# A change to a kernel

A Trainium2 kernel in raw Bass. Each change is traced through the code before it is run; then its result is given, and at the end why.

## The inputs

From the reference program:

~~~python
D_MODEL = 1024
BATCH = 1
SEQ = 256
DEPTH = 2
DEC_BATCH = 1
DEC_SEQ = 32
PAST_LEN = 256
CHUNK = 64
Q_BLOCK = 128
N_A_LAYERS = DEPTH // 2
N_B_LAYERS = DEPTH - N_A_LAYERS
MLA_HEADS = 12
QK_NOPE_DIM = 64
QK_ROPE_DIM = 32
V_HEAD_DIM = 64
Q_LORA = 384
KV_LORA = 256
ROPE_BASE = 10000.0
DIFF_HEADS = 6
DIFF_DIM = 64
MEM_LEN = 256
MEM_HEADS = 4
MEM_DIM = 64
MEM_WIDTH = MEM_HEADS * MEM_DIM
MAIN_WIDTH = MLA_HEADS * V_HEAD_DIM
MIX_WIDTH = MAIN_WIDTH + MEM_WIDTH
A_IN = Q_LORA + KV_LORA + QK_ROPE_DIM + MEM_WIDTH
B_Q = DIFF_HEADS * 2 * DIFF_DIM
B_IN = B_Q + MEM_WIDTH
B_V = DIFF_HEADS * 2 * DIFF_DIM
NUM_BUCKETS = 32
MAX_DISTANCE = 128
N_EXPERTS = 16
N_GROUPS = 4
EXPERTS_PER_GROUP = N_EXPERTS // N_GROUPS
TOP_K = 2
D_EXPERT = 512
DN_ALPHA = (2 * DEPTH) ** 0.25
DN_BETA = (8 * DEPTH) ** -0.25
EPS = 1e-6
kernel_name = 'yoco_mla_diffattn_grouped_moe_stream_step'
~~~

The reference program's inputs, by name, type and shape:

~~~text
x_prompt: float32 [1, 256, 1024]
x_sample: float32 [1, 32, 1024]
cache_mla_ckv: float32 [1, 1, 256, 256]
cache_mla_kpe: float32 [1, 1, 256, 32]
cache_diff_k: float32 [1, 256, 6, 2, 64]
cache_diff_v: float32 [1, 256, 6, 128]
cache_mem_k: float32 [2, 1, 256, 4, 64]
cache_mem_v: float32 [2, 1, 256, 4, 64]
mem_prompt: float32 [1, 256, 1024]
w_in_a: float32 [1, 1024, 928]
q_norm_g: float32 [1, 384]
kv_norm_g: float32 [1, 256]
w_uq: float32 [1, 384, 1152]
w_ukv: float32 [1, 256, 1536]
w_in_b: float32 [1, 1024, 1024]
w_kv_shared: float32 [1024, 1536]
lambda_q1: float32 [1, 64]
lambda_k1: float32 [1, 64]
lambda_q2: float32 [1, 64]
lambda_k2: float32 [1, 64]
diff_norm_g: float32 [1, 128]
rel_bias: float32 [32, 6]
w_mem_kv: float32 [2, 1024, 512]
w_out: float32 [2, 1024, 1024]
ln1_g: float32 [2, 1024]
ln1_b: float32 [2, 1024]
ln2_g: float32 [2, 1024]
ln2_b: float32 [2, 1024]
router_w: float32 [1024, 16]
router_bias: float32 [16]
expert_w_gate: float32 [2, 16, 1024, 512]
expert_w_up: float32 [2, 16, 1024, 512]
expert_w_down: float32 [2, 16, 512, 1024]
~~~

## The kernel

This version passes the check below. Parts that the changes do not touch are left out, as marked.

~~~python
import math
from contextlib import ExitStack
import numpy as np
import concourse.bass as bass
from concourse import mybir
F32 = mybir.dt.float32
I32 = mybir.dt.int32
U32 = mybir.dt.uint32
ALU = mybir.AluOpType
ACT = mybir.ActivationFunctionType
AX = mybir.AxisListType
D = 1024
SEQ, DEC, PAST, MEM = 256, 32, 256, 256
NT = SEQ + DEC
NK = SEQ + PAST + DEC
DEPTH = 2
CHUNK = 64
P = 128
KC = D // P
AH, NOPE, ROPE, VD = 12, 64, 32, 64
QKD = NOPE + ROPE
QL, KVL = 384, 256
BH, BD = 6, 64
BQ = BH * 2 * BD
MH, MD = 4, 64
MW = MH * MD
MAIN = AH * VD
A_IN = QL + KVL + ROPE + MW
NE, NG, EPG, FE = 16, 4, 4, 512
CAP = 64
PASSES = -(-NT // CAP)
PACK = 2 * NT
XGW = PACK + CAP
ROWS = NE * CAP
ALPHA = (2 * DEPTH) ** 0.25
EPS = 1e-6
MASKED = -1e30
LAM_INIT = 0.8 - 0.6 * math.exp(-0.3 * 1)
TOKS = [(0, P), (P, P), (2 * P, DEC)]
KEYS = [(0, P), (P, P), (2 * P, P), (3 * P, P), (4 * P, DEC)]
SAMPLE_KEY = SEQ
NSK = PAST + DEC
BIAS_D0 = SEQ + DEC - 1
BIAS_W = BIAS_D0 + P
BIAS_ROWS = P + 2
CONST = {}
_at = 0
for _name, _n in (("ident", P), ("ones", P), ("tri", P), ("cosq", NT), ("sinq", NT), ("rot", ROPE),
                  ("cost", 3 * 16), ("sint", 3 * 16), ("iota", PACK), ("rowbase", NE), ("tri4", EPG * EPG)):
    CONST[_name] = (_at, _n)
    _at += _n
CONST_W = _at
def shape_constants():
    c = np.zeros((P, CONST_W), np.float32)
    def put(name, rows, value):
        a, n = CONST[name]
        c[rows, a:a + n] = value
# ... lines 58 to 71 left out
    put("rot", slice(NOPE, QKD), rot)
    ct, st = np.zeros((3, P, half), np.float32), np.zeros((3, P, half), np.float32)
    for t, (a, n) in enumerate(TOKS):
        ct[t, :n], st[t, :n] = cos[a:a + n], sin[a:a + n]
    put("cost", slice(None), ct.transpose(1, 0, 2).reshape(P, -1))
    put("sint", slice(None), st.transpose(1, 0, 2).reshape(P, -1))
    put("iota", slice(None), np.arange(PACK))
    put("rowbase", slice(None), np.arange(NE) * CAP)
    put("tri4", slice(None), np.tril(np.ones((EPG, EPG)), -1).reshape(-1))
    d = np.arange(BIAS_W) - BIAS_D0
    n = np.abs(d)
    large = 8 + sum((n >= edge).astype(int) for edge in (12, 16, 23, 32, 46, 64, 91))
    bucket = np.where(d > 0, 16, 0) + np.where(n < 8, n, large)
    return c, (bucket[None, :] == np.arange(32)[:, None]).astype(np.float32)
def encoder_step(nc, ins, outs):
    ctx = ExitStack()
    with ctx:
        def sem(name):
            return ctx.enter_context(nc.semaphore(name))
        ARENA = 52900
        arena = ctx.enter_context(nc.sbuf_tensor("arena", [P, ARENA], F32))
        class Region:
            def __init__(self, start, end=ARENA):
                self.at, self.end = start, end
            def cut(self, *dims):
                n = int(np.prod(dims))
                v = arena[:, self.at:self.at + n]
                self.at += n
                assert self.at <= self.end, (self.at, self.end)
                if len(dims) == 2:
                    v = v.rearrange("p (a b) -> p a b", a=dims[0])
                elif len(dims) == 3:
                    v = v.rearrange("p (a b c) -> p a b c", a=dims[0], b=dims[1])
                return v
        SLOT = 4096
        base = Region(0)
        ring = [base.cut(SLOT) for _ in range(6)]
        x_tok = base.cut(3, D)
# ... lines 110 to 127 left out
        flag = ctx.enter_context(nc.sbuf_tensor("flag", [1, 1], I32))
        starts = ctx.enter_context(nc.sbuf_tensor("starts", [1, PASSES * NE], I32))
        out_row = ctx.enter_context(nc.sbuf_tensor("out_row", [P, 2 * 3], U32))
        def cst(name, rows=slice(0, P)):
            a, n = CONST[name]
            return const[rows, a:a + n]
        ident, ones, tri = cst("ident"), cst("ones"), cst("tri")
        Z = base.at
# ... lines 136 to 177 left out
        mem_raw1 = prob1_t[:, :, :].rearrange("p a b -> p (a b)").rearrange("p (s t w) -> p s t w", s=2, t=2)
        sq_tmp = Region(zk).cut(3, MAIN)
        head_ss = Region(zk + 3 * MAIN).cut(3, BH)
        zt = Region(ckv_at, ckv_at + 2 * NK)
        rel_tab, onehot, bias_row = zt.cut(BH), zt.cut(BIAS_W), zt.cut(BIAS_W)
        zm = Region(Z + 3 * D + 2 * D)
        xg_all = zm.cut(KC, XGW)
        pick = zm.cut(3, PACK)
        back = Region(Z + 5 * D).cut(2, 3, D)
        zm.at = max(zm.at, Z + 5 * D + 6 * D)
        xg = zm.cut(2, KC, CAP)
        hid = zm.cut(2, 256)
        hid_t = zm.cut(2, 2, P)
        y_out = zm.cut(2, 512)
        zr = Region(Z)
        act = zr.cut(2, 256)
# ... lines 194 to 217 left out
        bank = [ctx.enter_context(nc.psum_tensor(f"bank{i}", [P, 512], F32)) for i in range(8)]
        bias_dram = nc.dram_tensor("bias_rows", (BH, BIAS_ROWS, BIAS_W), F32, kind="Internal").ap()
        y_dram = nc.dram_tensor("expert_rows", (PASSES * ROWS, D), F32, kind="Internal").ap()
# ... lines 221 to 230 left out
        proj_ready = sem("proj_ready")
# ... lines 232 to 239 left out
        o_ready = sem("o_ready"); o_copied = sem("o_copied")
        lam_sum = sem("lam_sum"); lam_exp = sem("lam_exp")
        ss_ready = sem("ss_ready"); ss_root = sem("ss_root"); mix_ready = sem("mix_ready")
        var_ready = sem("var_ready"); var_root = sem("var_root"); ln_done = sem("ln_done")
        r_expd = sem("r_expd"); sel_ready = sem("sel_ready")
        pick_ready = sem("pick_ready"); starts_ready = sem("starts_ready")
        xg_ready = [sem(f"xg_ready{j}") for j in range(2)]
        gu_ready = [sem(f"gu_ready{j}") for j in range(2)]
        sig_ready = [sem(f"sig_ready{j}") for j in range(2)]
        h_ready = [sem(f"h_ready{j}") for j in range(2)]
        ht_ready = [sem(f"ht_ready{j}") for j in range(2)]
        ht_copied = [sem(f"ht_copied{j}") for j in range(2)]
        y_ready = [sem(f"y_ready{j}") for j in range(2)]
        y_copied = [sem(f"y_copied{j}") for j in range(2)]
        y_stored = [sem(f"y_stored{j}") for j in range(2)]
        dve_moe = sem("dve_moe")
        back_in = [sem(f"back_in{t}") for t in range(3)]
        OV = ("ov_w", "ov_xg", "ov_gu", "ov_sig", "ov_h", "ov_ht", "ov_htc", "ov_y", "ov_yc", "ov_st", "ov_dve")
        ov = [{n: sem(f"{n}_{l}") for n in OV} for l in range(DEPTH)]
        out_mem = sem("out_mem"); out_kv = sem("out_kv"); out_dk = sem("out_dk"); out_y = sem("out_y")
        RING0, RING = 5, 3
        stages = [
            ("bias", "v"), ("memx", "av" * 2), ("memkv", "av" * 2), ("x0", "vavav"), ("memt0", "av"),
            ("ckv", "aaa"), ("cq", "aaa"), ("qm", "av"), ("cqss", "a"), ("ckvt", "vav"), ("kpet", "vv"),
            ("v0", "av" * 5),
            ("kq0", "av" * 4 + "av" * 4), ("kq1", "av" * 4 + "av" * 4), ("kq2", "av" * 4 + "av" * 4),
            ("mixt0", "avava"), ("out0", "v" * 6), ("x1", "avava"), ("logit0", "a"), ("rank0", "v"), ("pack0", "av" * 8),
            ("x2", "avava"),
            ("kvs", "av" * 4 + "a"), ("qd", "av" * 4), ("kt1", "vavavav"), ("memt1", "av"),
            ("mixt1", "avava"), ("out1", "v" * 6), ("x3", "avava"), ("logit1", "a"), ("rank1", "v"), ("pack1", "av" * 8),
        ]
        job0, order = {}, ""
        for name, who in stages:
            job0[name] = len(order)
            order += who
        def emptied(n):
            return evac[order[n]], order[:n + 1].count(order[n])
        def ring_bank(n):
            return bank[RING0 + n % RING]
        def mine(name, who):
            a = job0[name]
            s = dict(stages)[name]
            return [(k, a + k) for k in range(len(s)) if s[k] == who]
        def job_end(name):
            return job0[name] + len(dict(stages)[name])
        steps = [[("mp", h) for h in range(MH)] + [("ms", 0)]
# ... lines 286 to 288 left out
        SEGS = {"mp": [(0, 256), (256, 512)], "ap": [(0, 128), (128, 384)], "dp": [(0, 128), (128, 384)]}
        BLOCKS = {"mp": [(0, 0, 0), (0, 1, 128), (1, 0, 256), (1, 1, 384)],
                  "ap": [(0, 0, 0), (1, 0, 128), (1, 1, 256)], "dp": [(0, 0, 0), (1, 0, 128), (1, 1, 256)]}
        NS = [len(s) for s in steps]
        def s_bank(n, m=0):
            return bank[((0, 1, 4), (5, 6, 7))[m][n % 3]]
        T_LAG, O_LAG = 2, 3
# ... lines 296 to 305 left out
        def wait_if(eng, s, value):
            if not isinstance(value, int) or value > 0:
                eng.wait_ge(s, value)
        class Own:
            def __init__(self, eng, own):
                self.eng, self.own, self.n, self.last = eng, own, {}, None
            def __call__(self, ins, s=None):
                s = self.own if s is None else s
                self.n[s.name] = self.n.get(s.name, 0) + 1
                ins.then_inc(s, 1)
                self.last = (s, self.n[s.name])
            def settle(self):
                self.eng.wait_ge(*self.last)
# ... lines 319 to 341 left out
            def half_loads(name, src, after):
                sp.wait_ge(proj_ready, job_end(after))
                v = src.rearrange("(p k) f -> p k f", k=KC)
                for i in range(2):
                    sp.dma_start(w_out[i], v[:, 4 * i:4 * i + 4, :]).then_inc(w_in[name], 16)
            def load_up(l, e, j, s):
                for u, name in enumerate(("expert_w_gate", "expert_w_up")):
                    src = ins[name][l][bass.ds(e, 1)].rearrange("o (p k) f -> (o p) k f", k=KC)
                    sp.dma_start(gu[j][:, u], src).then_inc(s, 16)
            def load_down(l, e, j, s):
                src = ins["expert_w_down"][l].rearrange("e (h p c) n -> e p h c n", h=2, c=2)
                for h in range(2):
                    sp.dma_start(dn[j][:, h], src[bass.ds(e, 1), :, h].rearrange("o p c n -> (o p) c n")).then_inc(s, 16)
            def experts(l, before_up0, before_down, before_up1):
                sp.wait_ge(proj_ready, job_end(before_up0))
                load_up(l, 0, 0, gu_in[0])
                sp.wait_ge(proj_ready, job_end(before_down))
                load_down(l, 0, 0, dn_in[0])
                load_down(l, 1, 1, dn_in[1])
                sp.wait_ge(proj_ready, job_end(before_up1))
                load_up(l, 1, 1, gu_in[1])
                with sp.Fori(1, NE // 2) as i:
                    for j in range(2):
                        sp.wait_ge(gu_ready[j], i + 8 * l)
                        load_up(l, 2 * i + j, j, gu_in[j])
                        sp.wait_ge(y_ready[j], i + 8 * l)
                        load_down(l, 2 * i + j, j, dn_in[j])
                sp.wait_ge(starts_ready, l + 1)
                more = sp.value_load(flag[0:1, 0:1], min_val=0, max_val=1)
                sp.wait_ge(y_ready[0], 8 * (l + 1))
                with sp.If(more > 0):
                    load_up(l, 0, 0, ov[l]["ov_w"])
                    load_down(l, 0, 0, ov[l]["ov_w"])
                    with sp.Fori(1, NE) as e:
                        sp.wait_ge(ov[l]["ov_y"], (PASSES - 1) * e)
                        load_up(l, e, 0, ov[l]["ov_w"])
                        load_down(l, e, 0, ov[l]["ov_w"])
                    sp.wait_ge(ov[l]["ov_y"], (PASSES - 1) * NE)
# ... lines 380 to 398 left out
            def skewed(first_query, heads, rows, cols):
                a = BIAS_D0 - first_query
                v = flat[heads, a:a + P * (BIAS_W - 1)].rearrange("h (q w) -> q h w", w=BIAS_W - 1)
                return v[0:rows, :, 0:cols]
# ... lines 403 to 421 left out
        def _(pe):
            mm, tr = nc.tensor.matmul, nc.tensor.transpose
            job = [0]
            def fill(name=None):
                n = job[0]
                if name:
                    assert job0[name] == n, (name, n, job0[name])
                if n >= RING:
                    pe.wait_ge(*emptied(n - RING))
                job[0] += 1
                return ring_bank(n)
            def to_features(name, src, ready, before):
                for t, (a, n) in enumerate(TOKS):
                    if ready is not None:
                        pe.wait_ge(ready, before + t + 1)
                    per = 4 if t < 2 else 8
                    for k0 in range(0, KC, per):
                        b = fill(name if t == 0 and k0 == 0 else None)
                        for k in range(per):
                            last = tr(b[:, k * n:(k + 1) * n], src[0:n, t, k0 + k::KC], ident[0:n, 0:n])
                        last.then_inc(proj_ready, 1)
# ... lines 443 to 550 left out
            def keys_queries(g):
# ... lines 552 to 561 left out
                for hh in range(4):
# ... lines 563 to 567 left out
                    last.then_inc(proj_ready, 1)
                    pe.wait_ge(*emptied(job[0] - 1))
                    b = fill()
                    mm(b[NOPE:QKD, 0:NT], cst("rot", slice(NOPE, QKD)), q_feat[NOPE:QKD, hh, :], start=True, stop=True,
                       tile_position=(64, 64)).then_inc(proj_ready, 1)
            def project_out(l):
                pe.wait_ge(w_in[f"out{l}"], 32)
                for t, (a, n) in enumerate(TOKS):
                    for c in range(2):
                        b = fill(f"out{l}" if (t, c) == (0, 0) else None)
                        if (t, c) == (0, 0):
                            pe.wait_ge(*emptied(job0[f"out{l}"] - 1))
                            pe.wait_ge(*emptied(job0[f"out{l}"] - 2))
                        for k in range(KC):
                            last = mm(b[0:n, :], x_feat[:, k, a:a + n], w_out[k // 4][:, k % 4, 512 * c:512 * (c + 1)],
                                      start=k == 0, stop=k == KC - 1)
                        last.then_inc(proj_ready, 1)
            def route(l):
                b = fill(f"logit{l}")
                pe.wait_ge(*emptied(job0[f"logit{l}"] - 1))
                pe.wait_ge(*emptied(job0[f"logit{l}"] - 2))
                for t, (a, n) in enumerate(TOKS):
                    for k in range(KC):
                        last = mm(b[0:n, NE * t:NE * (t + 1)], x_feat[:, k, a:a + n], router_w[:, k, :],
                                  start=k == 0, stop=k == KC - 1)
                last.then_inc(proj_ready, 1)
                b = fill(f"rank{l}")
                pe.wait_ge(sel_ready, l + 1)
                for t, (a, n) in enumerate(TOKS):
                    for u in range(t):
                        mm(b[0:n, NE * t:NE * (t + 1)], ones[:, 0:n], sel_any[:, NE * u:NE * (u + 1)],
                           start=u == 0, stop=False)
                    mm(b[0:n, NE * t:NE * (t + 1)], tri[0:n, 0:n], sel_any[0:n, NE * t:NE * (t + 1)],
                       start=t == 0, stop=True)
                for t, (a, n) in enumerate(TOKS):
                    last = mm(b[:, 3 * NE:4 * NE], ones[0:n, :], sel_any[0:n, NE * t:NE * (t + 1)],
                              start=t == 0, stop=t == 2)
                last.then_inc(proj_ready, 1)
                pe.wait_ge(pick_ready, l + 1)
                for k in range(KC):
                    for c in range(2):
                        b = fill(f"pack{l}" if (k, c) == (0, 0) else None)
                        for t, (a, n) in enumerate(TOKS):
                            last = mm(b[:, 0:NT], x_tok[0:n, t, k::KC], pick[0:n, t, NT * c:NT * (c + 1)],
                                      start=t == 0, stop=t == 2)
                        last.then_inc(proj_ready, 1)
            def expert_up(j):
                for k in range(KC):
                    for half in range(2):
                        last = mm(bank[j][64 * half:64 * half + 64, :].rearrange("p (u f) -> p u f", u=2),
                                  xg[:, j, k, :], gu[j][:, :, k, 256 * half:256 * half + 256],
                                  start=k == 0, stop=k == KC - 1, tile_position=(0, 64 * half))
                return last
            def expert_turn(j):
                for c in range(2):
                    last = tr(bank[2][:, P * c:P * c + P], hid[:, j, c::2], ident)
                return last
            def expert_down(j):
                for half in range(2):
                    for c in range(2):
                        for n in range(2):
                            last = mm(bank[3 + j][64 * n:64 * n + 64, :], hid_t[:, j, c, 64 * half:64 * half + 64],
                                          dn[j][:, half, c, 512 * n:512 * n + 512],
                                      start=(half, c) == (0, 0), stop=(half, c) == (1, 1), tile_position=(0, 64 * n))
                return last
            def experts(l):
                def up(i, j):
                    pe.wait_ge(gu_in[j], 32 * i + 256 * l + 32)
                    pe.wait_ge(xg_ready[j], i + 8 * l + 1)
                    expert_up(j).then_inc(gu_ready[j], 1)
                def down(i, j):
                    at = i + 8 * l
                    pe.wait_ge(h_ready[j], at + 1)
                    expert_turn(j).then_inc(ht_ready[j], 1)
                    pe.wait_ge(ht_copied[j], at + 1)
                    pe.wait_ge(dn_in[j], 32 * i + 256 * l + 32)
                    wait_if(pe, y_copied[j], at)
                    expert_down(j).then_inc(y_ready[j], 1)
                def pair(i, last=False):
                    up(i, 1)
                    down(i, 0)
                    if not last:
                        up(i + 1, 0)
                    down(i, 1)
                up(0, 0)
                pair(0)
                with pe.Fori(1, NE // 2 - 1) as i:
                    pair(i)
                pair(NE // 2 - 1, last=True)
                pe.wait_ge(starts_ready, l + 1)
                more = pe.value_load(flag[0:1, 0:1], min_val=0, max_val=1)
                with pe.If(more > 0):
                    o = ov[l]
                    with pe.Fori(0, NE) as e:
                        with pe.Fori(0, PASSES - 1) as q:
                            n = (PASSES - 1) * e + q
                            pe.wait_ge(o["ov_w"], 64 * e + 64)
                            pe.wait_ge(o["ov_xg"], n + 1)
                            expert_up(0).then_inc(o["ov_gu"], 1)
                            pe.wait_ge(o["ov_h"], n + 1)
                            expert_turn(0).then_inc(o["ov_ht"], 1)
                            pe.wait_ge(o["ov_htc"], n + 1)
                            expert_down(0).then_inc(o["ov_y"], 1)
            pe.wait_ge(const_in, 16)
            pe.wait_ge(bias_in, 32)
# ... lines 673 to 681 left out
            for l in range(2):
                pe.wait_ge(w_in[f"mem{l}"], 16)
                for t in range(2):
                    b = fill("memkv" if (l, t) == (0, 0) else None)
                    if (l, t) == (0, 0):
                        pe.wait_ge(*emptied(job0["memkv"] - 1))
                        pe.wait_ge(*emptied(job0["memkv"] - 2))
                    for k in range(KC):
                        last = mm(b[:, :], mem_feat_in[:, k, P * t:P * t + P], w_mem[l][:, k, :],
# ... lines 691 to 693 left out
            to_features("x0", x_tok, None, 0)
            pe.wait_ge(*emptied(job0["memkv"] + 1))
            pe.wait_ge(*emptied(job0["memkv"]))
            pe.wait_ge(smem_in, 32)
            for s, src in enumerate((mem_k0[:, 0], smem_k0)):
# ... lines 699 to 703 left out
            pe.wait_ge(w_in["ina"], 32)
            pe.wait_ge(*emptied(job0["x0"] + 4))
            pe.wait_ge(*emptied(job0["x0"] + 3))
            for t, (a, n) in enumerate(TOKS):
                b = fill("ckv" if t == 0 else None)
# ... lines 709 to 809 left out
        def _(ac):
            own = Own(ac, act_own)
            f = nc.scalar.activation
            def jobs(name):
                for k, n in mine(name, "a"):
                    ac.wait_ge(proj_ready, n + 1)
                    yield k, ring_bank(n)
            def out_of(ins):
                own(ins, evac["a"])
# ... lines 819 to 832 left out
            def copies(name, dst):
                for k, b in jobs(name):
                    d, s = dst(k, b)
                    out_of(nc.scalar.copy(d, s))
            def feat_dst(k, b):
                if k == 4:
                    return (x_feat[:, :, SEQ:NT], b[:, 0:KC * DEC].rearrange("p (k n) -> p k n", n=DEC))
                t, k0 = k // 2, 4 * (k % 2)
                return x_feat[:, k0:k0 + 4, P * t:P * t + P], b[:, :].rearrange("p (k n) -> p k n", n=P)
# ... lines 842 to 867 left out
            def attention(l):
                s0 = sum(NS[:l])
                def exps(n):
                    kind, h = steps[l][n]
                    b = s_bank(n)
                    ac.wait_ge(stats_ready, s0 + n + 1)
                    p = prob[:, n % 2, :] if l == 0 else prob1[:, n % 2].rearrange("p a b -> p (a b)")
                    if s0 + n >= 2:
                        ac.wait_ge(pt_ready, s0 + n - 1)
                    if kind in ("mp", "ap"):
                        for i, (a, z) in enumerate(SEGS[kind]):
                            last = f(p[:, a:z], b[:, a:z], ACT.Exp, bias=neg_max[:, n % 3, i:i + 1],
                                     accum_out=row_sum[:, n % 3, i:i + 1])
                            if i == 0:
                                own(last)
                    elif kind == "dp":
                        for m in range(2):
                            for i, (a, z) in enumerate(SEGS[kind]):
                                c = 2 * i + m
                                last = f(prob1[:, n % 2, m, a:z], prob1[:, n % 2, m, a:z], ACT.Exp,
                                         bias=neg_max[:, n % 3, c:c + 1], accum_out=row_sum[:, n % 3, c:c + 1])
                                if (m, i) != (1, 1):
                                    own(last)
                    else:
                        nk = MEM if kind == "ms" else NSK
                        src = p[:, 0:nk] if kind == "ds" else b[:, 0:nk]
                        last = f(p[:, 0:nk], src, ACT.Exp, bias=neg_max[:, n % 3, 0:1],
                                 accum_out=row_sum[:, n % 3, 0:1])
                    own(last, exp_done)
                def turned(n):
                    kind, h = steps[l][n]
                    ac.wait_ge(pt_ready, s0 + n + 1)
                    pt = (prob_t if l == 0 else prob1_t)[:, n % 2, :]
                    w = {"mp": 512, "ap": 384, "dp": 384}.get(kind, 2 * P)
                    last = nc.scalar.copy(pt[:, 0:w], bank[2][:, 0:w])
                    if kind in ("as", "ds"):
                        own(last)
                        last = nc.scalar.copy(pt[0:DEC, 2 * P:3 * P], bank[2][0:DEC, 2 * P:3 * P])
                    own(last, pt_copied)
                for n in range(NS[l] + T_LAG):
                    if l == 0 and n < NS[0] and n >= 5 and (n - 5) % 5 == 0:
                        keys_queries((n - 5) // 5)
                    if n < NS[l]:
                        exps(n)
                    if n >= T_LAG:
                        turned(n - T_LAG)
            def keys_queries(g):
                for k, b in jobs(f"kq{g}"):
                    hh = k // 2 % 4
                    if k < 8:
                        out_of(nc.scalar.copy(k_feat[0:NOPE, g % 2, hh, 0:NK // 2], b[0:NOPE, 0:NK // 2]))
                    else:
                        out_of(nc.scalar.mul(q_feat[0:QKD, hh, :], b[0:QKD, 0:NT], QKD ** -0.5))
            def roots(n):
                ac.wait_ge(var_ready, n + 1)
                own(f(rstd, mean_var[:, :, 1:2], ACT.Sqrt, bias=eps_col, scale=1.0), var_root)
            def act_expert(j):
                return f(act[:, j, :], bank[j][:, 0:256], ACT.Exp, scale=-1.0)
            def experts(l):
                def gate(i, j):
                    ac.wait_ge(gu_ready[j], i + 8 * l + 1)
                    act_expert(j).then_inc(sig_ready[j], 1)
                def store(i, j):
                    at = i + 8 * l
                    wait_if(ac, y_stored[j], 32 * i + 256 * l)
                    ac.wait_ge(y_ready[j], at + 1)
                    nc.scalar.copy(y_out[:, j, :], bank[3 + j][:, :]).then_inc(y_copied[j], 1)
                    ac.wait_ge(y_copied[j], at + 1)
                    for n in range(2):
                        ac.dma_start(y_dram[bass.ds(2 * CAP * i + CAP * j, CAP), 512 * n:512 * n + 512],
                                     y_out[64 * n:64 * n + 64, j, :]).then_inc(y_stored[j], 16)
                def pair(i, last=False):
                    gate(i, 1)
                    store(i, 0)
                    if not last:
                        gate(i + 1, 0)
                    store(i, 1)
                gate(0, 0)
                pair(0)
                with ac.Fori(1, NE // 2 - 1) as i:
                    pair(i)
                pair(NE // 2 - 1, last=True)
                ac.wait_ge(starts_ready, l + 1)
                more = ac.value_load(flag[0:1, 0:1], min_val=0, max_val=1)
                with ac.If(more > 0):
                    o = ov[l]
                    for j in range(2):
                        ac.wait_ge(y_stored[j], 256 * (l + 1))
                    with ac.Fori(0, NE) as e:
                        with ac.Fori(0, PASSES - 1) as q:
                            n = (PASSES - 1) * e + q
                            ac.wait_ge(o["ov_gu"], n + 1)
                            act_expert(0).then_inc(o["ov_sig"], 1)
                            ac.wait_ge(o["ov_y"], n + 1)
                            nc.scalar.copy(y_out[:, 0, :], bank[3][:, :]).then_inc(o["ov_yc"], 1)
                            ac.wait_ge(o["ov_yc"], n + 1)
                            for c in range(2):
                                ac.dma_start(y_dram[bass.ds(CAP * e + ROWS * q + ROWS, CAP), 512 * c:512 * c + 512],
                                             y_out[64 * c:64 * c + 64, 0, :]).then_inc(o["ov_st"], 16)
                            ac.wait_ge(o["ov_st"], 32 * n + 32)
            def after_attention(l):
                copies(f"mixt{l}", feat_dst)
                roots(2 * l)
                copies(f"x{2 * l + 1}", feat_dst)
                ac.wait_ge(r_cleared, l + 1)
                for k, b in jobs(f"logit{l}"):
                    own(f(r_exp[:, 0:2 * NE], b[:, 0:2 * NE], ACT.Exp, scale=-1.0))
                    out_of(f(r_exp[0:DEC, 2 * NE:3 * NE], b[0:DEC, 2 * NE:3 * NE], ACT.Exp, scale=-1.0))
                copies(f"pack{l}", lambda k, b: (xg_all[:, k // 2, NT * (k % 2):NT * (k % 2) + NT], b[:, 0:NT]))
                experts(l)
                roots(2 * l + 1)
            attention(0)
            after_attention(0)
            copies("x2", feat_dst)
            def kvs_dst(k, b):
                t, c = k // 3, k % 3
                n = TOKS[t][1]
                kt = (0, 1, 4)[t]
                return {0: [(k_new[0:n, t, 0:512], b[0:n, :])],
                        1: [(k_new[0:n, t, 512:BQ], b[0:n, 0:256]), (v_all[0:n, kt, 0:256], b[0:n, 256:512])],
                        2: [(v_all[0:n, kt, 256:BQ], b[0:n, :])]}[c]
# ... lines 989 to 1005 left out
        def _(ve):
            own = Own(ve, dve_own)
            V = nc.vector
            tt, ts, stt, red = V.tensor_tensor, V.tensor_scalar, V.scalar_tensor_tensor, V.tensor_reduce
            def step(ins, s=None):
                own(ins, s)
                own.settle()
            def jobs(name):
                for k, n in mine(name, "v"):
                    ve.wait_ge(proj_ready, n + 1)
                    yield k, ring_bank(n)
            def out_of(ins):
                own(ins, evac["v"])
            def copies(name, dst):
                for k, b in jobs(name):
                    d, s = dst(k, b)
                    out_of(V.tensor_copy(d, s))
            def feat_dst(k, b):
                if k == 4:
                    return (x_feat[:, :, SEQ:NT], b[:, 0:KC * DEC].rearrange("p (k n) -> p k n", n=DEC))
                t, k0 = k // 2, 4 * (k % 2)
                return x_feat[:, k0:k0 + 4, P * t:P * t + P], b[:, :].rearrange("p (k n) -> p k n", n=P)
# ... lines 1028 to 1064 left out
            def ckvt_dst(k, b):
                if k < 2:
                    return ckv_feat[:, k, 0:512], b[:, :]
                return ckv_feat[:, :, 512:NK], b[:, 0:2 * DEC].rearrange("p (c n) -> p c n", c=2)
# ... lines 1069 to 1083 left out
            def keys_queries(g):
                for k, b in jobs(f"kq{g}"):
                    hh = k // 2 % 4
                    if k < 8:
                        out_of(V.tensor_copy(k_feat[0:NOPE, g % 2, hh, NK // 2:NK], b[0:NOPE, 0:NK // 2]))
                    else:
                        r = slice(NOPE, QKD)
                        own(tt(rope_tmp[r, :], b[r, 0:NT], cst("sinq", r), ALU.mult), evac["v"])
                        step(tt(q_feat[r, hh, :], q_feat[r, hh, :], cst("cosq", r), ALU.mult))
                        step(tt(q_feat[r, hh, :], q_feat[r, hh, :], rope_tmp[r, :], ALU.add), q_ready)
# ... lines 1094 to 1175 left out
            def layernorm(n, signal):
                for t in range(3):
                    for c in range(2):
                        own(V.bn_stats(bn[:, t, 6 * c:6 * c + 6], x_tok[:, t, 512 * c:512 * c + 512]))
                    own.settle()
                    own(V.bn_aggr(mean_var[:, t, :], bn[:, t, :]), var_ready if t == 2 else None)
                ve.wait_ge(var_root, n + 1)
                step(V.reciprocal(rstd, rstd))
                ve.wait_ge(ln_in, 32 * (n + 1))
                for t in range(3):
                    x = x_tok[:, t, :]
                    step(ts(x, x, mean_var[:, t, 0:1], rstd[:, t, :], ALU.subtract, ALU.mult))
                    step(tt(x, x, ln_par[:, 0, :], ALU.mult))
                    step(tt(x, x, ln_par[:, 1, :], ALU.add), signal)
# ... lines 1190 to 1196 left out
                def ranks(src, n, g, e, out):
                    v = src.rearrange("p (g e) -> p g e", e=4)
                    other, self_ = (v.unsqueeze(2).broadcast_to([P, n, 4, 4]), v.unsqueeze(3).broadcast_to([P, n, 4, 4]))
                    g4, e4 = (z.rearrange("p (g i j) -> p g i j", i=4, j=4) for z in (g, e))
                    own(tt(g4, other, self_, ALU.is_gt))
                    step(tt(e4, other, self_, ALU.is_equal))
                    t4 = cst("tri4").unsqueeze(1).broadcast_to([P, n, 16])
                    step(tt(e.rearrange("p (g k) -> p g k", k=16), e.rearrange("p (g k) -> p g k", k=16), t4, ALU.mult))
                    step(tt(g, g, e, ALU.add))
                    step(red(out.rearrange("p (g i) -> p g i", i=4), g4, AX.X, ALU.add))
# ... lines 1207 to 1216 left out
                def chosen(src, s, out):
                    step(tt(picked, src, sel[:, s, :], ALU.mult))
                    step(red(out, picked.rearrange("p (t e) -> p t e", e=NE), AX.X, ALU.add))
# ... lines 1220 to 1253 left out
            def hidden(j, s, n, signal):
                ts(act[:, j, :], act[:, j, :], 1.0, None, ALU.add).then_inc(s, 1)
                ve.wait_ge(s, n + 1)
                V.reciprocal(act[:, j, :], act[:, j, :]).then_inc(s, 1)
                ve.wait_ge(s, n + 2)
                tt(act[:, j, :], act[:, j, :], bank[j][:, 0:256], ALU.mult).then_inc(s, 1)
                ve.wait_ge(s, n + 3)
                tt(hid[:, j, :], act[:, j, :], bank[j][:, 256:512], ALU.mult).then_inc(signal, 1)
            def hidden_t(j, signal):
                V.tensor_copy(hid_t[:, j].rearrange("p c n -> p (c n)"), bank[2][:, 0:256]).then_inc(signal, 1)
            def experts(l):
                def form(i, j):
                    ve.wait_ge(sig_ready[j], i + 8 * l + 1)
                    hidden(j, dve_moe, 6 * i + 3 * j + 48 * l, h_ready[j])
                def turned(i, j):
                    ve.wait_ge(ht_ready[j], i + 8 * l + 1)
                    hidden_t(j, ht_copied[j])
                def pair(i, last=False):
                    turned(i, 0)
                    form(i, 1)
                    turned(i, 1)
                    if not last:
                        form(i + 1, 0)
                form(0, 0)
                pair(0)
                with ve.Fori(1, NE // 2 - 1) as i:
                    pair(i)
                pair(NE // 2 - 1, last=True)
                ve.wait_ge(starts_ready, l + 1)
                more = ve.value_load(flag[0:1, 0:1], min_val=0, max_val=1)
                with ve.If(more > 0):
                    o = ov[l]
                    with ve.Fori(0, NE) as e:
                        with ve.Fori(0, PASSES - 1) as q:
                            n = (PASSES - 1) * e + q
                            ve.wait_ge(o["ov_sig"], n + 1)
                            hidden(0, o["ov_dve"], 3 * (PASSES - 1) * e + 3 * q, o["ov_h"])
                            ve.wait_ge(o["ov_ht"], n + 1)
                            hidden_t(0, o["ov_htc"])
            def after_attention(l):
# ... lines 1294 to 1298 left out
                    out_of(stt(x, x, ALPHA, b[0:n, :], ALU.mult, ALU.add))
                own(V.memset(counts, 0.0))
                step(V.memset(r_exp, 0.0), r_cleared)
                layernorm(2 * l, ln_done)
                copies(f"x{2 * l + 1}", feat_dst)
                route(l)
                for k, b in jobs(f"pack{l}"):
                    out_of(V.tensor_copy(xg_all[:, k // 2, NT * (k % 2):NT * (k % 2) + NT], b[:, 0:NT]))
                for t in range(3):
                    own(ts(x_tok[:, t, :], x_tok[:, t, :], ALPHA, None, ALU.mult))
                experts(l)
                for t, (a, n) in enumerate(TOKS):
                    ve.wait_ge(back_in[t], 32 * (l + 1))
                    for s in range(2):
                        step(stt(x_tok[0:n, t, :], back[0:n, s, t, :], gates[0:n, s, t:t + 1], x_tok[0:n, t, :],
                                 ALU.mult, ALU.add))
                layernorm(2 * l + 1, ln_done)
# ... lines 1316 to 1359 left out
        def _(po):
            own = Own(po, pool_own)
            G = nc.gpsimd
# ... lines 1363 to 1365 left out
            for c, w, name in ((0, KVL, "ckv"), (KVL, ROPE, "kpe")):
                po.dma_start(ckv_past[:, :, c:c + w],
                             ins["cache_mla_" + name][0, 0].rearrange("(t p) f -> p t f", p=P)).then_inc(cache_in, 16)
            po.wait_ge(*emptied(job0["bias"]))
            po.dma_start(bias_dram, bias_row[0:BH, :].unsqueeze(1).broadcast_to([BH, BIAS_ROWS, BIAS_W])).then_inc(bias_out, 16)
            po.wait_ge(*emptied(job0["kpet"] + 1))
            for g in range(2):
                for hh in range(4):
# ... lines 1374 to 1376 left out
            def ln_load(g, b, l):
                for i, name in enumerate((g, b)):
                    po.dma_start(ln_par[:, i, :], ins[name][l].partition_broadcast(P)).then_inc(ln_in, 16)
            def layer(l):
                po.wait_ge(o_ready, sum(NS[:l + 1]))
                if l == 1:
                    po.wait_ge(out_dk, 64)
                ln_load("ln1_g", "ln1_b", l)
                po.wait_ge(ln_done, 6 * l + 3)
                ln_load("ln2_g", "ln2_b", l)
                own(G.memset(xg_all[:, :, PACK:XGW], 0.0))
                own.settle()
                for n in range(job_end(f"pack{l}") - 2, job_end(f"pack{l}")):
                    po.wait_ge(*emptied(n))
                po.wait_ge(starts_ready, l + 1)
                more = po.value_load(flag[0:1, 0:1], min_val=0, max_val=1)
                def pair(i):
                    for j in range(2):
                        wait_if(po, gu_ready[j], i + 8 * l)
                        at = po.value_load(starts[0:1, bass.ds(2 * i + j, 1)], min_val=0, max_val=PACK)
                        G.tensor_copy(xg[:, j], xg_all[:, :, bass.ds(at, CAP)]).then_inc(xg_ready[j], 1)
                pair(0)
                with po.Fori(1, NE // 2) as i:
                    pair(i)
                for j in range(2):
                    po.wait_ge(y_stored[j], 256 * (l + 1))
                def bring_back(rows):
                    for t, (a, n) in enumerate(TOKS):
                        for s in range(2):
                            c = 3 * s + t
                            po.indirect_dma_start(back[0:n, s, t, :], None, y_dram[0:rows, :],
                                                  bass.IndirectOffsetOnAxis(out_row[0:n, c:c + 1], axis=0)).then_inc(back_in[t], 16)
                with po.If(more < 1):
                    bring_back(ROWS)
                with po.If(more > 0):
                    o = ov[l]
                    with po.Fori(0, NE) as e:
                        with po.Fori(0, PASSES - 1) as q:
                            n = (PASSES - 1) * e + q
                            at = po.value_load(starts[0:1, bass.ds(NE * q + NE + e, 1)], min_val=0, max_val=PACK)
                            G.tensor_copy(xg[:, 0], xg_all[:, :, bass.ds(at, CAP)]).then_inc(o["ov_xg"], 1)
                            po.wait_ge(o["ov_st"], 32 * n + 32)
                    bring_back(PASSES * ROWS)
            layer(0)
            layer(1)
_INS = ["x_prompt", "x_sample", "cache_mla_ckv", "cache_mla_kpe", "cache_diff_k", "cache_diff_v", "cache_mem_k",
        "cache_mem_v", "mem_prompt", "w_in_a", "q_norm_g", "kv_norm_g", "w_uq", "w_ukv", "w_in_b", "w_kv_shared",
        "lambda_q1", "lambda_k1", "lambda_q2", "lambda_k2", "diff_norm_g", "rel_bias", "w_mem_kv", "w_out", "ln1_g",
        "ln1_b", "ln2_g", "ln2_b", "router_w", "router_bias", "expert_w_gate", "expert_w_up", "expert_w_down"]
_OUTS = [("y_prompt", (1, SEQ, D)), ("y_sample", (1, DEC, D)),
# ... lines 1427 to 1431 left out
def kernel(**inputs):
# ... lines 1433 to 1437 left out
    arrays.update(constants=constants, bucket_onehot=onehot)
    arrays = {f"in_{name}": a for name, a in arrays.items()}
    ins = {name[3:]: nc.dram_tensor(name, a.shape, mybir.dt.from_np(a.dtype), kind="ExternalInput").ap()
           for name, a in arrays.items()}
    outs = {name: nc.dram_tensor(f"out_{name}", shape, F32, kind="ExternalOutput").ap() for name, shape in _OUTS}
# ... lines 1443 to 1446 left out
~~~

## The check

Each version is built for the chip and then run in the instruction-level simulator with its race detector on. The run must end, and the outputs must be finite and agree with the reference within bounds. A version can fail by a data race, a semaphore race, a deadlock, NaN or inf, wrong values, a read of memory that it has not written, or a refusal by the build. The simulator fills memory that was never written with NaN and refuses most reads of bytes that still belong to an earlier tile.

## Change 1, to the kernel above

~~~diff
--- before.py
+++ after.py
@@ -46,7 +46,7 @@
 CONST = {}
 _at = 0
 for _name, _n in (("ident", P), ("ones", P), ("tri", P), ("cosq", NT), ("sinq", NT), ("rot", ROPE),
-                  ("cost", 3 * 16), ("sint", 3 * 16), ("iota", PACK), ("rowbase", NE), ("tri4", EPG * EPG)):
+                  ("cost", 3 * 16), ("sint", 3 * 16), ("iota", XGW), ("rowbase", NE), ("tri4", EPG * EPG)):
     CONST[_name] = (_at, _n)
     _at += _n
 CONST_W = _at
@@ -75,7 +75,7 @@
         ct[t, :n], st[t, :n] = cos[a:a + n], sin[a:a + n]
     put("cost", slice(None), ct.transpose(1, 0, 2).reshape(P, -1))
     put("sint", slice(None), st.transpose(1, 0, 2).reshape(P, -1))
-    put("iota", slice(None), np.arange(PACK))
+    put("iota", slice(None), np.arange(XGW))
     put("rowbase", slice(None), np.arange(NE) * CAP)
     put("tri4", slice(None), np.tril(np.ones((EPG, EPG)), -1).reshape(-1))
     d = np.arange(BIAS_W) - BIAS_D0
@@ -181,10 +181,8 @@
         zt = Region(ckv_at, ckv_at + 2 * NK)
         rel_tab, onehot, bias_row = zt.cut(BH), zt.cut(BIAS_W), zt.cut(BIAS_W)
         zm = Region(Z + 3 * D + 2 * D)
-        xg_all = zm.cut(KC, XGW)
-        pick = zm.cut(3, PACK)
-        back = Region(Z + 5 * D).cut(2, 3, D)
-        zm.at = max(zm.at, Z + 5 * D + 6 * D)
+        back = zm.cut(2, 3, D)
+        pick = zm.cut(3, XGW)
         xg = zm.cut(2, KC, CAP)
         hid = zm.cut(2, 256)
         hid_t = zm.cut(2, 2, P)
@@ -243,6 +241,7 @@
         var_ready = sem("var_ready"); var_root = sem("var_root"); ln_done = sem("ln_done")
         r_expd = sem("r_expd"); sel_ready = sem("sel_ready")
         pick_ready = sem("pick_ready"); starts_ready = sem("starts_ready")
+        packed = [sem(f"packed{j}") for j in range(2)]
         xg_ready = [sem(f"xg_ready{j}") for j in range(2)]
         gu_ready = [sem(f"gu_ready{j}") for j in range(2)]
         sig_ready = [sem(f"sig_ready{j}") for j in range(2)]
@@ -254,7 +253,7 @@
         y_stored = [sem(f"y_stored{j}") for j in range(2)]
         dve_moe = sem("dve_moe")
         back_in = [sem(f"back_in{t}") for t in range(3)]
-        OV = ("ov_w", "ov_xg", "ov_gu", "ov_sig", "ov_h", "ov_ht", "ov_htc", "ov_y", "ov_yc", "ov_st", "ov_dve")
+        OV = ("ov_w", "ov_pk", "ov_xg", "ov_gu", "ov_sig", "ov_h", "ov_ht", "ov_htc", "ov_y", "ov_yc", "ov_st", "ov_dve")
         ov = [{n: sem(f"{n}_{l}") for n in OV} for l in range(DEPTH)]
         out_mem = sem("out_mem"); out_kv = sem("out_kv"); out_dk = sem("out_dk"); out_y = sem("out_y")
         RING0, RING = 5, 3
@@ -263,10 +262,10 @@
             ("ckv", "aaa"), ("cq", "aaa"), ("qm", "av"), ("cqss", "a"), ("ckvt", "vav"), ("kpet", "vv"),
             ("v0", "av" * 5),
             ("kq0", "av" * 4 + "av" * 4), ("kq1", "av" * 4 + "av" * 4), ("kq2", "av" * 4 + "av" * 4),
-            ("mixt0", "avava"), ("out0", "v" * 6), ("x1", "avava"), ("logit0", "a"), ("rank0", "v"), ("pack0", "av" * 8),
+            ("mixt0", "avava"), ("out0", "v" * 6), ("x1", "avava"), ("logit0", "a"), ("rank0", "v"),
             ("x2", "avava"),
             ("kvs", "av" * 4 + "a"), ("qd", "av" * 4), ("kt1", "vavavav"), ("memt1", "av"),
-            ("mixt1", "avava"), ("out1", "v" * 6), ("x3", "avava"), ("logit1", "a"), ("rank1", "v"), ("pack1", "av" * 8),
+            ("mixt1", "avava"), ("out1", "v" * 6), ("x3", "avava"), ("logit1", "a"), ("rank1", "v"),
         ]
         job0, order = {}, ""
         for name, who in stages:
@@ -603,14 +602,12 @@
                     last = mm(b[:, 3 * NE:4 * NE], ones[0:n, :], sel_any[0:n, NE * t:NE * (t + 1)],
                               start=t == 0, stop=t == 2)
                 last.then_inc(proj_ready, 1)
-                pe.wait_ge(pick_ready, l + 1)
+            def expert_pack(j, at):
                 for k in range(KC):
-                    for c in range(2):
-                        b = fill(f"pack{l}" if (k, c) == (0, 0) else None)
-                        for t, (a, n) in enumerate(TOKS):
-                            last = mm(b[:, 0:NT], x_tok[0:n, t, k::KC], pick[0:n, t, NT * c:NT * (c + 1)],
-                                      start=t == 0, stop=t == 2)
-                        last.then_inc(proj_ready, 1)
+                    for t, (a, n) in enumerate(TOKS):
+                        last = mm(bank[5 + j][:, CAP * k:CAP * (k + 1)], x_tok[0:n, t, k::KC],
+                                  pick[0:n, t, bass.ds(at, CAP)], start=t == 0, stop=t == 2)
+                return last
             def expert_up(j):
                 for k in range(KC):
                     for half in range(2):
@@ -631,6 +628,9 @@
                                       start=(half, c) == (0, 0), stop=(half, c) == (1, 1), tile_position=(0, 64 * n))
                 return last
             def experts(l):
+                def pack(i, j):
+                    at = pe.value_load(starts[0:1, bass.ds(2 * i + j, 1)], min_val=0, max_val=PACK)
+                    expert_pack(j, at).then_inc(packed[j], 1)
                 def up(i, j):
                     pe.wait_ge(gu_in[j], 32 * i + 256 * l + 32)
                     pe.wait_ge(xg_ready[j], i + 8 * l + 1)
@@ -645,22 +645,30 @@
                     expert_down(j).then_inc(y_ready[j], 1)
                 def pair(i, last=False):
                     up(i, 1)
+                    if not last:
+                        pack(i + 1, 0)
                     down(i, 0)
                     if not last:
                         up(i + 1, 0)
+                        pack(i + 1, 1)
                     down(i, 1)
+                pe.wait_ge(pick_ready, l + 1)
+                expert_pack(0, 0).then_inc(packed[0], 1)
                 up(0, 0)
+                pe.wait_ge(starts_ready, l + 1)
+                pack(0, 1)
                 pair(0)
                 with pe.Fori(1, NE // 2 - 1) as i:
                     pair(i)
                 pair(NE // 2 - 1, last=True)
-                pe.wait_ge(starts_ready, l + 1)
                 more = pe.value_load(flag[0:1, 0:1], min_val=0, max_val=1)
                 with pe.If(more > 0):
                     o = ov[l]
                     with pe.Fori(0, NE) as e:
                         with pe.Fori(0, PASSES - 1) as q:
                             n = (PASSES - 1) * e + q
+                            at = pe.value_load(starts[0:1, bass.ds(NE * q + NE + e, 1)], min_val=0, max_val=PACK)
+                            expert_pack(0, at).then_inc(o["ov_pk"], 1)
                             pe.wait_ge(o["ov_w"], 64 * e + 64)
                             pe.wait_ge(o["ov_xg"], n + 1)
                             expert_up(0).then_inc(o["ov_gu"], 1)
@@ -923,7 +931,12 @@
                 own(f(rstd, mean_var[:, :, 1:2], ACT.Sqrt, bias=eps_col, scale=1.0), var_root)
             def act_expert(j):
                 return f(act[:, j, :], bank[j][:, 0:256], ACT.Exp, scale=-1.0)
+            def fill_xg(j):
+                return nc.scalar.copy(xg[:, j].rearrange("p k n -> p (k n)"), bank[5 + j][:, :])
             def experts(l):
+                def take(i, j):
+                    ac.wait_ge(packed[j], i + 8 * l + 1)
+                    fill_xg(j).then_inc(xg_ready[j], 1)
                 def gate(i, j):
                     ac.wait_ge(gu_ready[j], i + 8 * l + 1)
                     act_expert(j).then_inc(sig_ready[j], 1)
@@ -938,11 +951,16 @@
                                      y_out[64 * n:64 * n + 64, j, :]).then_inc(y_stored[j], 16)
                 def pair(i, last=False):
                     gate(i, 1)
+                    if not last:
+                        take(i + 1, 0)
                     store(i, 0)
                     if not last:
                         gate(i + 1, 0)
+                        take(i + 1, 1)
                     store(i, 1)
+                take(0, 0)
                 gate(0, 0)
+                take(0, 1)
                 pair(0)
                 with ac.Fori(1, NE // 2 - 1) as i:
                     pair(i)
@@ -956,6 +974,8 @@
                     with ac.Fori(0, NE) as e:
                         with ac.Fori(0, PASSES - 1) as q:
                             n = (PASSES - 1) * e + q
+                            ac.wait_ge(o["ov_pk"], n + 1)
+                            fill_xg(0).then_inc(o["ov_xg"], 1)
                             ac.wait_ge(o["ov_gu"], n + 1)
                             act_expert(0).then_inc(o["ov_sig"], 1)
                             ac.wait_ge(o["ov_y"], n + 1)
@@ -973,7 +993,6 @@
                 for k, b in jobs(f"logit{l}"):
                     own(f(r_exp[:, 0:2 * NE], b[:, 0:2 * NE], ACT.Exp, scale=-1.0))
                     out_of(f(r_exp[0:DEC, 2 * NE:3 * NE], b[0:DEC, 2 * NE:3 * NE], ACT.Exp, scale=-1.0))
-                copies(f"pack{l}", lambda k, b: (xg_all[:, k // 2, NT * (k % 2):NT * (k % 2) + NT], b[:, 0:NT]))
                 experts(l)
                 roots(2 * l + 1)
             attention(0)
@@ -1302,11 +1321,9 @@
                 layernorm(2 * l, ln_done)
                 copies(f"x{2 * l + 1}", feat_dst)
                 route(l)
-                for k, b in jobs(f"pack{l}"):
-                    out_of(V.tensor_copy(xg_all[:, k // 2, NT * (k % 2):NT * (k % 2) + NT], b[:, 0:NT]))
+                experts(l)
                 for t in range(3):
                     own(ts(x_tok[:, t, :], x_tok[:, t, :], ALPHA, None, ALU.mult))
-                experts(l)
                 for t, (a, n) in enumerate(TOKS):
                     ve.wait_ge(back_in[t], 32 * (l + 1))
                     for s in range(2):
@@ -1384,20 +1401,8 @@
                 ln_load("ln1_g", "ln1_b", l)
                 po.wait_ge(ln_done, 6 * l + 3)
                 ln_load("ln2_g", "ln2_b", l)
-                own(G.memset(xg_all[:, :, PACK:XGW], 0.0))
-                own.settle()
-                for n in range(job_end(f"pack{l}") - 2, job_end(f"pack{l}")):
-                    po.wait_ge(*emptied(n))
                 po.wait_ge(starts_ready, l + 1)
                 more = po.value_load(flag[0:1, 0:1], min_val=0, max_val=1)
-                def pair(i):
-                    for j in range(2):
-                        wait_if(po, gu_ready[j], i + 8 * l)
-                        at = po.value_load(starts[0:1, bass.ds(2 * i + j, 1)], min_val=0, max_val=PACK)
-                        G.tensor_copy(xg[:, j], xg_all[:, :, bass.ds(at, CAP)]).then_inc(xg_ready[j], 1)
-                pair(0)
-                with po.Fori(1, NE // 2) as i:
-                    pair(i)
                 for j in range(2):
                     po.wait_ge(y_stored[j], 256 * (l + 1))
                 def bring_back(rows):
@@ -1409,13 +1414,7 @@
                 with po.If(more < 1):
                     bring_back(ROWS)
                 with po.If(more > 0):
-                    o = ov[l]
-                    with po.Fori(0, NE) as e:
-                        with po.Fori(0, PASSES - 1) as q:
-                            n = (PASSES - 1) * e + q
-                            at = po.value_load(starts[0:1, bass.ds(NE * q + NE + e, 1)], min_val=0, max_val=PACK)
-                            G.tensor_copy(xg[:, 0], xg_all[:, :, bass.ds(at, CAP)]).then_inc(o["ov_xg"], 1)
-                            po.wait_ge(o["ov_st"], 32 * n + 32)
+                    po.wait_ge(ov[l]["ov_st"], 32 * NE * (PASSES - 1))
                     bring_back(PASSES * ROWS)
             layer(0)
             layer(1)
~~~

### Trace

1. The diff, in order:
 - Constants: `iota` grows from 576 to 640 columns.
 - Layout: `xg_all` goes, `back` heads `zm`, `pick` becomes [3, 640], and `xg`, `hid`, `hid_t`, `y_out` shift.
 - Semaphores: `packed[0..1]` and `ov_pk` are new.
 - Stages: `pack0`, `pack1` (16 ring jobs each) go.
 - PE: `expert_pack` writes bank 5+j from `x_tok` and `pick[..., bass.ds(at, CAP)]`; `starts` is loaded on PE.
 - ACT: `take`/`fill_xg` copy bank 5+j to `xg[:, j]`.
 - DVE: the pack copies go; scaling of `x_tok` by `ALPHA` moves after `experts(l)`.
 - Pool: memset, pack waits and xg copies go; one `ov_st` wait replaces the overflow loop.

2. Layout. Before, `xg_all` took 5120 words and `pick` 1728, so `xg` began 6848 words past Z+5D. Now `back` takes 6144 and `pick` 1920: 8064. The shift is 1216 words, 4864 bytes. The tail is 1024+512+512+1024 = 3072, so `zm` ends at Z+16256, and `iota` adds 64 more words. Z depends on lines left out, as do neighbours such as `prob1_t`; the total cannot be formed. `back` keeps its offset, Z+5D, and no longer overlaps `pick`.

3. Is `pick` written over all 640 columns? Its write is in the left-out part of `route`. `at` is at most 576, so `bass.ds(at, 64)` ends at 640, in bounds. If the write spans `cst("iota")`, columns 576 to 639 match no position below 576 and hold 0, which replaces the removed memset. The printed lines show no conflict.

4. Operands. `x_tok[0:n, t, k::KC]` gives 128 stationary columns, `pick` 64 moving columns, and the output is [128, 64] fp32. Eight such outputs fill 512 columns, one bank. Each k runs start, middle, stop before the next k starts, so clearing `has_written` over the bank harms no open group. ACT reads PSUM and writes SBUF, which the Trainium skill's PSUM page allows. `xg[:, j]` is contiguous, 8×64, so the flattening matches.

5. Ring phase. Counting the stages, `x1` is jobs 99–103, `logit0` 104, `rank0` 105. Banks: 103 is bank 6, 104 bank 7, 105 bank 5. Does `expert_pack(0, 0)` hit bank 5 while DVE reads rank0? PE waits `pick_ready`; packed positions need the ranks and counts, so the reads should precede it, though those lines are left out. Bank 6 was waited on by `emptied(job0["logit0"] - 1)`. In layer 1, `x3` is 148–152, `logit1` 153 (bank 5), `rank1` 154 (bank 6). Bank 5 is free through `sel_ready`, which depends on ACT's exponentials, and `pack(0, 1)` into bank 6 follows `starts_ready`.

6. First trips. PE: pack(0,0), `packed[0]`=1. ACT: take(0,0), `xg_ready[0]`=1. PE: up(0,0), `gu_ready[0]`=1, then pack(0,1). ACT: gate(0,0), take(0,1). PE: up(0,1), pack(1,0), down(0,0), up(1,0), pack(1,1), down(0,1). ACT: gate(0,1), take(1,0), store(0,0), gate(1,0), take(1,1), store(0,1). Every wait has its increment ahead of it in PE's order; no cycle. Pool formerly waited for `starts_ready` before filling `xg`, so its producer cannot hang on the experts.

7. Reuse, middle trip i=3. pack(4,0) overwrites bank 5: up(3,0) earlier waited `xg_ready[0]` ≥ 4, so ACT's copy is done. take(4,0) overwrites `xg[:, 0]`: ACT's gate(3,0) had waited `gu_ready[0]` ≥ 4, after up(3,0). The j=1 side is alike through up(3,1) and gate(3,1). The Fori runs i=1..6, the last packing 7; the final pair packs nothing. Each `packed[j]` gets 8 increments per layer, matching `i + 8 * l + 1`.

8. Overflow. n = 4e+q runs 0 to 63. `ov_pk` reaches n+1, ACT fills, `ov_xg` reaches n+1. Pool's old per-step `ov_st` wait is gone; is bank 3 exposed? ACT waits `ov_st` ≥ 32n+32 before its next fill, and PE's next up needs that fill, so bank 3 and `y_out` are free. Pool's final 32·16·4 = 2048 equals 64 trips of 32. Entry is covered by ACT's `y_stored` waits before its first fill.

9. The moved scaling, against PE. The new packs read unscaled `x_tok`, and DVE scales after `experts(l)`. Its last `turned(7, 1)` waits `ht_ready[1]` ≥ 8(l+1), which PE raises after all packs; in overflow, the last `ov_ht` wait does the same. This write-after-read is ordered.

10. The moved scaling, against DVE itself. The lines now stand next to each other: `own(ts(x_tok[:, t, :], x_tok[:, t, :], ALPHA, None, ALU.mult))` for t=0,1,2, then `ve.wait_ge(back_in[t], 32 * (l + 1))`, then `step(stt(x_tok[0:n, t, :], ... x_tok[0:n, t, :], ...))`. `own` only increments `dve_own`; no `settle` follows. Formerly `experts(l)` lay between, and its `ve.wait_ge(s, n + 1)` waited on later DVE instructions, covering the three scalings. Does `back_in[0]` order them now? Pool issues the gathers after `y_stored` or `ov_st`, which come from expert work before the scalings; nothing in that chain waits for them.

11. So at t=0, s=0 the `stt` reads and rewrites `x_tok[0:128, 0, :]` with no semaphore path from the `ts` that wrote it. The Trainium skill's VectorE page says the drain does not make a same-engine read-after-write safe and asks for a semaphore. It also reports that one intervening DVE op removed stale reads on the chip; two scalings intervene, so silicon values may be right. That measurement is no wait, and a detector that orders by semaphores sees none. The first `step` settles on a `dve_own` count above all three scalings, so t=1 and t=2 are covered; the exposed pair is t=0, in both layers.

12. Remaining places. `ln_par`: Pool's loads and waits are unchanged. `back` is written after `y_stored`, when the packs are finished. `x2` fills bank 6 first (job 106), and its features can only follow layernorm, far after ACT's copies. Hidden uses of `pack` names cannot be seen.

13. Weighing. The exposed read-after-write in step 10 is on every schedule and needs no overflow. The layout and the hidden `pick` write are possible faults only. The forecast is a data race on `x_tok[:, 0, :]` between the scaling and the first combine in layer 0; the doubt is whether the detector accepts in-order DVE instructions two apart.

Verdict before the run: it fails with a data race (chance of passing: 27 in 100).

### Result

The version failed with a data race.

~~~text
RaceCondition: Single-core race (core 0)
READ(arena) without proper synchronization with prior op WRITE(arena) which is DVE instruction #364, but this READ is only synchronized with DVE instructions through #363.
Prior Instruction I-4505 : DVE TensorScalarPtr out=[dt.float32@arena_set+24576:[[52900, 128], [1, 1024]]] in=[dt.float32@arena_set+24576:[[52900, 128], [1, 1024]], 1.4142135623730951] op0=AluOpType.mult reverse0=False op1=AluOpType.bypass reverse1=False apply_transpose=False is_tensor_scalar_addr=False is_scalar_tensor_tensor=False is_tensor_tensor_scan=False negate_second_output=False  update:S[dve_own]++1
Current Instruction I-4510 : DVE TensorScalarPtr wait:S[back_in0]>=32 out=[dt.float32@arena_set+24576:[[52900, 128], [1, 1024]]] in=[dt.float32@arena_set+37716:[[52900, 128], [1, 1024]], dt.float32@arena_set+32590:[[52900, 128], [1, 1]], dt.float32@arena_set+24576:[[52900, 128], [1, 1024]]] op0=AluOpType.mult reverse0=False op1=AluOpType.add reverse1=False apply_transpose=False is_tensor_scalar_addr=False is_scalar_tensor_tensor=True is_tensor_tensor_scan=False negate_second_output=False  update:S[dve_own]++1
~~~

## Trying a fix

Steps 10 and 11 found it: write I-4505, DVE instruction #364, is the `ALPHA` scaling for t=0; read I-4510 is the first combine, ordered only through #363 despite `back_in0` at 32. The repair is to supply a `dve_own` wait between them.

~~~diff
--- before.py
+++ after.py
@@ -1325,4 +1325,5 @@
                 for t in range(3):
                     own(ts(x_tok[:, t, :], x_tok[:, t, :], ALPHA, None, ALU.mult))
+                own.settle()
                 for t, (a, n) in enumerate(TOKS):
                     ve.wait_ge(back_in[t], 32 * (l + 1))
~~~

`own.settle()` waits for the `dve_own` count of the third scaling, so all three writes are complete before any combine, in both layers. The scalings lie outside the runtime loops and the `If`, so the count is fixed, and it needs no other engine, so no deadlock arises. What remains is a hidden fault in the second layer, in the unprinted write of `pick` or in the shifted layout; the printed orderings there look sound. Chance of passing: 84 in 100.

The patched version passed the check.

The run confirms that one wait clears the race in both layers; it was not run on a chip. The patch cures the fault and keeps the whole change. `own.settle()` also holds the first combine for the scalings of t=1 and t=2, which the first `step` would cover anyway for the combines after it. No other printed place needs the same repair. The pass does not show that the overflow branch was taken.

## Why change 1 failed

The deciding rule is on the Trainium skill's VectorE page: queue order and the drain do not make a same-engine read-after-write safe; a semaphore wait does. In the original kernel the `ve.wait_ge(s, n + 1)` waits in `hidden`, met by later DVE instructions, stood between the scalings and the combine. By that page's measurement of one intervening op, harm on a chip is unlikely here (not run).

The trace in hindsight. Steps 10 and 11 decided it, and both hold: step 10 named the missing settle, and step 11 the exact pair. Recounted: `rank0` is job 105 in bank 5, `rank1` job 154 in bank 6; `zm` ends at Z+16256; 64 overflow trips give 2048; all agree. Steps 2, 3 and 5 rested in part on left-out lines: Z, the write of `pick`, and what precedes `pick_ready` and `starts_ready`. The patched version keeps those places as they are, so the check accepts the layout and the hidden `pick` write for its inputs. Step 13 calls the two instructions "two apart"; two scalings stand between them, so they are three apart. Its doubt, whether the detector accepts such a pair by queue order alone, is settled: it does not. The trace named no second fault, and the run showed none.

To carry over. When a block that contained an engine's own semaphore waits is moved from between a write and a later read on VectorE, check that some remaining wait still covers the write; a wait on a DMA semaphore that does not depend on it does not.
